# Start-up loads on the sync queue, RMS-norm matmuls placed inside the second projection unit, post-norm scaling shared with GpSimd, and output drained by halves

A Trainium2 kernel in raw Bass, reviewed for correctness before it was run.

## The reference

~~~python
import math
import jax, jax.numpy as jnp
from jax import lax
import numpy as np
D_MODEL = 1024
BATCH = 1
SEQ = 512
DEPTH = 2
DEC_BATCH = 1
DEC_SEQ = 64
PAST_LEN = 256
CHUNK = 64
N_MEM = 256
HEAD_DIM = 64
SB_HEADS = 8
SB_WIDTH = SB_HEADS * HEAD_DIM
CONV_WIDTH = 256
CONV_K = 3
HG_HEADS = 4
HG_WIDTH = HG_HEADS * HEAD_DIM
MIX_WIDTH = SB_WIDTH + CONV_WIDTH + HG_WIDTH
MEM_HEADS = 4
MEM_HEAD_DIM = D_MODEL // MEM_HEADS
D_FF = 2816
Q_BLOCK = 128
N_SUBLAYERS = 4
EPS = 1e-6
F_FLOOR = 1e-30
IN_SPLITS = (SB_WIDTH,) * 3 + (CONV_WIDTH,) * 3 + (HG_WIDTH,) * 4
IN_WIDTH = sum(IN_SPLITS)
IN_OFFSETS = tuple(int(o) for o in np.cumsum(IN_SPLITS)[:-1])
kernel_name = "hybrid_stream_sb_conv_hgrn2_step"
def rmsnorm(x, g):
    xf = x.astype(jnp.float32)
    y = xf * lax.rsqrt(jnp.mean(xf * xf, axis=-1, keepdims=True) + EPS)
    return (y * g.astype(jnp.float32)).astype(x.dtype)
def swiglu(h, w_gu, w_down):
    gate, up = jnp.split(h @ w_gu, 2, axis=-1)
    return (jax.nn.silu(gate) * up) @ w_down
def _sb_block(q, k, v, q_pos0):
    scale = 1.0 / math.sqrt(q.shape[-1])
    z = jnp.einsum('bthd,bshd->bhts', q, k).astype(jnp.float32) * scale
    t_pos = q_pos0 + jnp.arange(q.shape[1])
    s_pos = jnp.arange(k.shape[1])
    mask = s_pos[None, :] < t_pos[:, None]
    log_keep = jnp.where(mask, jax.nn.log_sigmoid(-z), 0.0)
    log_rest = lax.cumsum(log_keep, axis=3, reverse=True) - log_keep
    w = jnp.where(mask, jnp.exp(jnp.where(mask, jax.nn.log_sigmoid(z) + log_rest, 0.0)), 0.0)
    return jnp.einsum('bhts,bshd->bthd', w.astype(v.dtype), v)
def stick_breaking_attention(q, k, v, q_pos0):
    tq = q.shape[1]
    outs = []
    for start in range(0, tq, Q_BLOCK):
        stop = min(start + Q_BLOCK, tq)
        k_end = q_pos0 + stop
        outs.append(_sb_block(q[:, start:stop], k[:, :k_end], v[:, :k_end], q_pos0 + start))
    return jnp.concatenate(outs, axis=1) if len(outs) > 1 else outs[0]
def causal_short_conv(u, past, w):
    t = u.shape[1]
    full = jnp.concatenate([past, u], axis=1)
    y = full[:, 0:t] * w[0]
    for j in range(1, CONV_K):
        y = y + full[:, j:j + t] * w[j]
    return y, full[:, t:]
def hgrn_lower_bounds(logits):
    p = jax.nn.softmax(logits.astype(jnp.float32), axis=0)
    return jnp.cumsum(p, axis=0) - p[0:1]
def hgrn2_recurrence(q, log_f, k, v, s0):
    b_sz, t, h, _ = q.shape
    dv = v.shape[-1]
    pad = (-t) % CHUNK
    n = (t + pad) // CHUNK
    def blocks(a):
        a = jnp.pad(a.astype(jnp.float32), ((0, 0), (0, pad), (0, 0), (0, 0)))
        return a.reshape(b_sz, n, CHUNK, h, a.shape[-1]).transpose(1, 0, 3, 2, 4)
    causal = jnp.tril(jnp.ones((CHUNK, CHUNK), dtype=bool))[:, :, None]
    def step(s, blk):
        qc, gc, kc, vc = blk
        b = jnp.cumsum(gc, axis=2)
        inter = jnp.einsum('bhtk,bhkv->bhtv', qc * jnp.exp(b), s)
        diff = b[:, :, :, None, :] - b[:, :, None, :, :]
        decay = jnp.where(causal, jnp.exp(jnp.where(causal, diff, 0.0)), 0.0)
        scores = jnp.einsum('bhtsk,bhsk->bhts', qc[:, :, :, None, :] * decay, kc)
        o = inter + jnp.einsum('bhts,bhsv->bhtv', scores, vc)
        b_last = b[:, :, -1:, :]
        s = jnp.exp(b_last[:, :, 0, :])[..., None] * s + jnp.einsum('bhsk,bhsv->bhkv', kc * jnp.exp(b_last - b), vc)
        return s, o
    s, o = lax.scan(step, s0.astype(jnp.float32), (blocks(q), blocks(log_f), blocks(k), blocks(v)))
    o = o.transpose(1, 0, 3, 2, 4).reshape(b_sz, n * CHUNK, h, dv)[:, :t]
    return o.astype(v.dtype), s
def memory_kv(mem, g, w_k, w_v):
    b_sz, n, _ = mem.shape
    m = rmsnorm(mem, g)
    k = (m @ w_k).reshape(b_sz, n, MEM_HEADS, MEM_HEAD_DIM)
    v = (m @ w_v).reshape(b_sz, n, MEM_HEADS, MEM_HEAD_DIM)
    return k, v
def memory_attention(h, mem_k, mem_v, w_q, w_o):
    b_sz, t, _ = h.shape
    q = (h @ w_q).reshape(b_sz, t, MEM_HEADS, MEM_HEAD_DIM)
    s = jnp.einsum('bthd,bnhd->bhtn', q, mem_k).astype(jnp.float32) / math.sqrt(MEM_HEAD_DIM)
    p = jax.nn.softmax(s, axis=-1).astype(mem_v.dtype)
    o = jnp.einsum('bhtn,bnhd->bthd', p, mem_v).reshape(b_sz, t, D_MODEL)
    return o @ w_o
def trunk(x, q_pos0, sb_k_past, sb_v_past, conv_past, hg_past, mem_k, mem_v, params):
    (norm_pre, norm_post, ffn1_gu, ffn1_down, w_in, conv_w, hg_lb, hg_norm, w_out,
     w_mq, w_mo, ffn2_gu, ffn2_down) = params
    b_sz, t, _ = x.shape
    lb_all = hgrn_lower_bounds(hg_lb)
    new_k, new_v, new_conv, new_hg = [], [], [], []
    for l in range(DEPTH):
        h = rmsnorm(x, norm_pre[l, 0])
        x = x + 0.5 * rmsnorm(swiglu(h, ffn1_gu[l], ffn1_down[l]), norm_post[l, 0])
        h = rmsnorm(x, norm_pre[l, 1])
        sb_q, sb_k, sb_v, cv_b, cv_c, cv_h, hg_q, hg_f, hg_i, hg_g = jnp.split(h @ w_in[l], IN_OFFSETS, axis=-1)
        k_l = sb_k.reshape(b_sz, t, SB_HEADS, HEAD_DIM)
        v_l = sb_v.reshape(b_sz, t, SB_HEADS, HEAD_DIM)
        sb_out = stick_breaking_attention(
            sb_q.reshape(b_sz, t, SB_HEADS, HEAD_DIM),
            jnp.concatenate([sb_k_past[l], k_l], axis=1),
            jnp.concatenate([sb_v_past[l], v_l], axis=1), q_pos0).reshape(b_sz, t, SB_WIDTH)
        conv_y, conv_state = causal_short_conv(cv_c * cv_h, conv_past[l], conv_w[l])
        conv_out = cv_b * conv_y
        lb = lb_all[l]
        a = hg_f.astype(jnp.float32)
        f = lb + (1.0 - lb) * jax.nn.sigmoid(a)
        log_f = jnp.log(jnp.maximum(f, F_FLOOR))
        k_hg = (1.0 - lb) * jax.nn.sigmoid(-a)
        o_hg, s_hg = hgrn2_recurrence(
            hg_q.reshape(b_sz, t, HG_HEADS, HEAD_DIM), log_f.reshape(b_sz, t, HG_HEADS, HEAD_DIM),
            k_hg.reshape(b_sz, t, HG_HEADS, HEAD_DIM), hg_i.reshape(b_sz, t, HG_HEADS, HEAD_DIM), hg_past[l])
        o_hg = rmsnorm(o_hg, hg_norm[l].reshape(HG_HEADS, HEAD_DIM)).reshape(b_sz, t, HG_WIDTH) * jax.nn.silu(hg_g)
        mix = jnp.concatenate([sb_out, conv_out, o_hg], axis=-1) @ w_out[l]
        x = x + rmsnorm(mix, norm_post[l, 1])
        h = rmsnorm(x, norm_pre[l, 2])
        x = x + rmsnorm(memory_attention(h, mem_k[l], mem_v[l], w_mq[l], w_mo[l]), norm_post[l, 2])
        h = rmsnorm(x, norm_pre[l, 3])
        x = x + 0.5 * rmsnorm(swiglu(h, ffn2_gu[l], ffn2_down[l]), norm_post[l, 3])
        new_k.append(k_l)
        new_v.append(v_l)
        new_conv.append(conv_state)
        new_hg.append(s_hg.astype(x.dtype))
    return x, jnp.stack(new_k), jnp.stack(new_v), jnp.stack(new_conv), jnp.stack(new_hg)
def setup_inputs(seed: int = 0) -> dict:
    key = jax.random.key(seed)
    ks = jax.random.split(key, 32)
    f32 = jnp.float32
    def nrm(k, shape, scale=1.0):
        return jax.random.normal(k, shape, f32) * scale
    def wt(k, shape, fan_in):
        return jax.random.normal(k, shape, f32) * fan_in ** -0.5
    def gain(k, shape):
        return 1.0 + 0.01 * jax.random.normal(k, shape, f32)
    return {
        "x_prompt": nrm(ks[0], (BATCH, SEQ, D_MODEL)),
        "x_sample": nrm(ks[1], (DEC_BATCH, DEC_SEQ, D_MODEL)),
        "mem_prompt": nrm(ks[2], (BATCH, N_MEM, D_MODEL)),
        "cache_sb_k": nrm(ks[3], (DEPTH, DEC_BATCH, PAST_LEN, SB_HEADS, HEAD_DIM)),
        "cache_sb_v": nrm(ks[4], (DEPTH, DEC_BATCH, PAST_LEN, SB_HEADS, HEAD_DIM)),
        "cache_mem_k": nrm(ks[5], (DEPTH, DEC_BATCH, N_MEM, MEM_HEADS, MEM_HEAD_DIM)),
        "cache_mem_v": nrm(ks[6], (DEPTH, DEC_BATCH, N_MEM, MEM_HEADS, MEM_HEAD_DIM)),
        "state_conv": nrm(ks[7], (DEPTH, DEC_BATCH, CONV_K - 1, CONV_WIDTH)),
        "state_hgrn": nrm(ks[8], (DEPTH, DEC_BATCH, HG_HEADS, HEAD_DIM, HEAD_DIM), 0.5),
        "norm_pre": gain(ks[9], (DEPTH, N_SUBLAYERS, D_MODEL)),
        "norm_post": gain(ks[10], (DEPTH, N_SUBLAYERS, D_MODEL)),
        "ffn1_gu": wt(ks[11], (DEPTH, D_MODEL, 2 * D_FF), D_MODEL),
        "ffn1_down": wt(ks[12], (DEPTH, D_FF, D_MODEL), D_FF),
        "w_in": wt(ks[13], (DEPTH, D_MODEL, IN_WIDTH), D_MODEL),
        "conv_w": wt(ks[14], (DEPTH, CONV_K, CONV_WIDTH), CONV_K),
        "hg_lb": nrm(ks[15], (DEPTH, HG_WIDTH), 0.1),
        "hg_norm": gain(ks[16], (DEPTH, HG_WIDTH)),
        "w_out": wt(ks[17], (DEPTH, MIX_WIDTH, D_MODEL), MIX_WIDTH),
        "mem_norm": gain(ks[18], (DEPTH, D_MODEL)),
        "w_mk": wt(ks[19], (DEPTH, D_MODEL, D_MODEL), D_MODEL),
        "w_mv": wt(ks[20], (DEPTH, D_MODEL, D_MODEL), D_MODEL),
        "w_mq": wt(ks[21], (DEPTH, D_MODEL, D_MODEL), D_MODEL),
        "w_mo": wt(ks[22], (DEPTH, D_MODEL, D_MODEL), D_MODEL),
        "ffn2_gu": wt(ks[23], (DEPTH, D_MODEL, 2 * D_FF), D_MODEL),
        "ffn2_down": wt(ks[24], (DEPTH, D_FF, D_MODEL), D_FF),
    }
def reference(x_prompt, x_sample, mem_prompt, cache_sb_k, cache_sb_v, cache_mem_k, cache_mem_v,
              state_conv, state_hgrn, norm_pre, norm_post, ffn1_gu, ffn1_down, w_in, conv_w, hg_lb,
              hg_norm, w_out, mem_norm, w_mk, w_mv, w_mq, w_mo, ffn2_gu, ffn2_down):
    params = (norm_pre, norm_post, ffn1_gu, ffn1_down, w_in, conv_w, hg_lb, hg_norm, w_out,
              w_mq, w_mo, ffn2_gu, ffn2_down)
    mem_kv_p = [memory_kv(mem_prompt, mem_norm[l], w_mk[l], w_mv[l]) for l in range(DEPTH)]
    mem_k_p = jnp.stack([kv[0] for kv in mem_kv_p])
    mem_v_p = jnp.stack([kv[1] for kv in mem_kv_p])
    b_p = x_prompt.shape[0]
    dt = x_prompt.dtype
    empty_kv = jnp.zeros((DEPTH, b_p, 0, SB_HEADS, HEAD_DIM), dt)
    conv0 = jnp.zeros((DEPTH, b_p, CONV_K - 1, CONV_WIDTH), dt)
    hg0 = jnp.zeros((DEPTH, b_p, HG_HEADS, HEAD_DIM, HEAD_DIM), jnp.float32)
    y_prompt, sb_k_p, sb_v_p, conv_p, hg_p = trunk(
        x_prompt, 0, empty_kv, empty_kv, conv0, hg0, mem_k_p, mem_v_p, params)
    y_sample, sb_k_s, sb_v_s, conv_s, hg_s = trunk(
        x_sample, cache_sb_k.shape[2], cache_sb_k, cache_sb_v, state_conv, state_hgrn,
        cache_mem_k, cache_mem_v, params)
    return (y_prompt, y_sample, sb_k_p, sb_v_p, conv_p, hg_p, mem_k_p, mem_v_p,
            sb_k_s, sb_v_s, conv_s, hg_s)
_drawn_inputs = setup_inputs
def setup_inputs(seed=0):
    import zlib
    import numpy as np
    out = dict(_drawn_inputs(seed))
    spreads = {}
    factors = {'norm_post': 3.597, 'hg_norm': 8.0, 'mem_norm': 4.87, 'cache_sb_k': 3.784}
    for name, (base, spread) in spreads.items():
        noise = np.random.default_rng([zlib.crc32(name.encode()), seed]).standard_normal(out[name].shape)
        drawn = base * np.exp(spread * noise) if base else spread * noise
        out[name] = __import__('jax').numpy.asarray(drawn.astype(out[name].dtype))
    for name, factor in factors.items():
        out[name] = (out[name] * factor).astype(out[name].dtype)
    return out
~~~

## The kernel before

This version passed the check below.

Parts that the change does not touch are left out, as marked.

~~~python
from contextlib import ExitStack
import concourse.bass as bass
from concourse import mybir
F32 = mybir.dt.float32
F32R = mybir.dt.float32r
BF16 = mybir.dt.bfloat16
U8 = mybir.dt.uint8
ALU = mybir.AluOpType
ACT = mybir.ActivationFunctionType
AX = mybir.AxisListType
P = 128
D = 1024
DEPTH = 2
KD = D // P
SEQ, DEC, PAST, NMEM = 512, 64, 256, 256
T = SEQ + DEC
HT = T // 2
FF = 2816
KF = FF // P
KU = KF // 2
SBH, HD = 8, 64
NCH = SEQ // P
EPS = 1e-6
F_FLOOR = 1e-30
NEG = -1e30
LN_SPLIT = 2.0 ** -60
MH, MHD = 4, 256
Q0, B0, HQ0, K0, C0, HF0, H0, HG0, V0, HI0 = 0, 4, 6, 8, 12, 14, 16, 18, 20, 24
IN_PLACE = ([HQ0, HQ0 + 1, HF0, HF0 + 1, HI0, HI0 + 1, HG0, HG0 + 1]
            + [Q0 + i for i in range(4)] + [K0 + i for i in range(4)] + [V0 + i for i in range(4)]
            + [B0, B0 + 1, C0, C0 + 1, H0, H0 + 1])
NHG = 8
NIN = len(IN_PLACE)
PHASES = [("F1", 2 * KF, KD), ("D1", 2 * KD, KU), ("IN", NIN, KD), ("OUT", KD, KD), ("MK", KD, KD),
          ("MVQ", 2 * KD, KD), ("MO", KD, KD), ("F2", 2 * KF, KD), ("D2", 2 * KD, KU)]
UNITS = sum(n for _, n, _ in PHASES)
TILES = {"F1": 2 * KF, "D1": KD, "IN": NIN, "OUT": KD, "MK": 0, "MVQ": KD, "MO": KD, "F2": 2 * KF, "D2": KD}
NT = sum(TILES.values())
Z_OFF = [0, SEQ, 2 * SEQ, 2 * SEQ - P]
ZW = 2 * SEQ + 2 * P
SW = SBH // 2 * DEC
LEVELS = 7
U_SIG, U_FORGET, U_LN, U_SCAN, U_GATE, U_ITOK, U_DIAG = 4, 5, 6, 7, 8, 9, 10
U_LEV = 8
U_KEND = U_LEV + LEVELS + 1
U_QDEC = U_KEND + 1
U_KTOK = U_KEND + 2
U_OUT = U_KTOK + 1
U_SQ, U_NORM = U_OUT + NCH, U_OUT + NCH + 1
def unit_base(l, phase):
    names = [p[0] for p in PHASES]
    return l * UNITS + sum(n for _, n, _ in PHASES[:names.index(phase)])
def tile_base(l, phase):
    names = [p[0] for p in PHASES]
    return l * NT + sum(TILES[n] for n in names[:names.index(phase)])
# ... lines 56 to 61 left out
def hybrid_trunk(nc, i, o):
    ctx = ExitStack()
    with ctx:
# ... lines 65 to 67 left out
        H = KD * T
# ... lines 69 to 71 left out
        G = H + 2 * KD * T
# ... lines 73 to 111 left out
        W = G + 2 * KF * T
# ... lines 113 to 115 left out
        M = W + 6 * KU * P
# ... lines 117 to 132 left out
        negb = place("negb", [P, P], BF16, m0 + 1208)
        ident, ntri, nones, ones, bones = (cst[:, n, :] for n in range(5))
        eps = small[:, 0:1]
        lbv = small[:, 1:5]
# ... lines 137 to 144 left out
        PS = ctx.enter_context(nc.psum_tensor("PS", [P, 8, 512], F32))
        BK = [PS[:, n, :] for n in range(8)]
        PX = [PS[:, 2 * n:2 * n + 2, :] for n in range(2)]
        PL = [PS[:, 4 + 2 * n:6 + 2 * n, :] for n in range(2)]
        PAIR = PX + PL
        SET = [PS[:, 3 * n:3 * n + 3, :].rearrange("p b t -> p (b t)") for n in range(2)]
        def sem(name):
            return ctx.enter_context(nc.semaphore(name))
        cst_l = sem("cst_loaded")
        xin_l = sem("x_loaded")
        w_l = [sem(f"w_loaded{s}") for s in range(2)]
        whi_r, wlo_r = sem("w_hi_ready"), sem("w_lo_ready")
        unit_d = sem("unit_products_done")
        tile_e = sem("psum_tile_emptied")
        mkv_e = sem("memory_tile_emptied")
        sq_r, acc_r, ms_r, rs_r, mt_r, y0_r, rt_r, bc_d = (sem(n) for n in ("square_ready", "squares_added", "mean_square_ready",
                                                            "rinv_ready", "mean_squares_by_token", "root_estimated", "root_refined", "rinv_spread"))
        x_r, hi_r, lo_r, y_r = sem("x_ready"), sem("h_hi_ready"), sem("h_lo_ready"), sem("y_scaled")
        xt_d = sem("x_transposed")
        par_d, par_r = sem("gains_transposed"), sem("gains_ready")
        sg_r, ut_r, pr_r, ahi_r, alo_r = (sem(n) for n in ("silu_ready", "up_ready", "inner_ready",
                                                                 "a_hi_ready", "a_lo_ready"))
        dch, ach, pch = sem("vector_step"), sem("scalar_step"), sem("pool_step")
        cache_l, conv_l = sem("caches_loaded"), sem("conv_state_loaded")
        tp_d, tp_e = sem("token_major_done"), sem("token_major_emptied")
        kout_s = sem("k_rows_stored")
        mixst_s = sem("mix_outputs_stored")
# ... lines 172 to 196 left out
        gpost = lambda l, n, k: par[:, 64 + (l * 4 + n) * 8 + k:64 + (l * 4 + n) * 8 + k + 1]
        gmem = lambda l, k: par[:, 128 + l * 8 + k:129 + l * 8 + k]
        cw = lambda l, j, c: par[:, 144 + l * 6 + j * 2 + c:145 + l * 6 + j * 2 + c]
        gh = lambda l, c: par[:, 160 + l * 2 + c:161 + l * 2 + c]
        added = lambda n: (2 * KD - 3) * (n // 2) + (KD - 1) * (n % 2)
        def part(ap, n, second):
            w = 1 << n
            c0 = w // 2 * second
            if n < LEVELS:
                return ap[:, :, :].rearrange("p c (n w) -> p (c n) w", w=w)[:, :, c0:c0 + w // 2]
            return ap[:, :, 0:SEQ].rearrange("p c (n w) -> p c n w", w=w)[:, :, :, c0:c0 + w // 2]
        flat = lambda pair: pair.rearrange("p b t -> p (b t)")
        halves = lambda ap: ap.rearrange("p (h t) -> p h t", h=2)
        POST = {"D1": 0, "OUT": 1, "MO": 2, "D2": 3}
        NU = DEPTH * UNITS
        NXA = NCH + 1
        rows = lambda b: P if b < NCH else DEC
        NJ = 2 + SBH
        block = ctx.enter_context(nc.Block())
        @block.sync
        def _(sp):
            def view(w):
                return w.rearrange("(k p) m -> p k m", p=P)
            def stream(a, n, kt, src):
                def load(r, s):
                    sp.dma_start(raw[:, s, 0:kt * P].rearrange("p (k m) -> p k m", k=kt), src(r, s)).then_inc(w_l[s], 16)
                first = 0
                if a == 0:
                    load(0, 0)
                    load(0, 1)
                    first = 1
                with sp.Fori(first, n // 2) as r:
                    for s in range(2):
                        sp.wait_ge(wlo_r, r * 2 + (a + s - 1))
                        load(r, s)
            for l in range(DEPTH):
                for f, (pu, pd, gu, dn) in enumerate((("F1", "D1", i["ffn1_gu"], i["ffn1_down"]),
                                                      ("F2", "D2", i["ffn2_gu"], i["ffn2_down"]))):
                    if f == 1:
                        for ph, w in (("IN", "w_in"), ("OUT", "w_out"), ("MK", "w_mk"), ("MVQ", "w_mv"), ("MO", "w_mo")):
                            v = view(i[w][l])
                            if ph == "IN":
                                a = unit_base(l, ph)
                                c0 = (NIN - NHG) * P
                                stream(a, NHG, KD, lambda r, s, v=v: v[:, :, bass.ds(r * 256 + (c0 + s * P), P)])
                                stream(a + NHG, NIN - NHG, KD, lambda r, s, v=v: v[:, :, bass.ds(r * 256 + s * P, P)])
                                continue
# ... lines 244 to 248 left out
                    v = view(gu[l])
                    stream(unit_base(l, pu), 2 * KF, KD, lambda r, s, v=v: v[:, :, bass.ds(r * P + s * FF, P)])
                    v = view(dn[l])
                    stream(unit_base(l, pd), 2 * KD, KU, lambda r, s, v=v: v[:, s * KU:(s + 1) * KU, bass.ds(r * P, P)])
        @block.tensor
        def _(pe):
            mm = nc.tensor.matmul
            def products(s, kt, out, lhs, rhs, first, last):
                n = 0
                for k in range(kt):
                    for a, b in ((0, 0), (0, 1), (1, 0)):
                        m = mm(out, lhs(a, k), rhs(b, k), start=(first and n == 0), stop=(last and n == 3 * kt - 1))
                        n += 1
                return m
            wt = lambda s: (lambda part, k: (w_hi, w_lo)[part][:, s, k * P:(k + 1) * P])
            def unit(u, s, hi, lo, kt=KD, k0=0, first=True, last=True, slot=None, gate=None, middle=None):
                pe.wait_ge(wlo_r, u + 1)
                slot = s if slot is None else slot
                n = 0
                for k in range(kt):
                    if gate:
                        gate(k)
                    if middle and k in middle:
                        middle[k]()
                    for a, b in ((0, 0), (0, 1), (1, 0)):
                        for h in range(2):
                            m = mm(PL[slot][:, h, 0:HT], wt(s)(a, k), (hi, lo)[b][:, k0 + k, h * HT:(h + 1) * HT],
                                   start=(first and n == 0), stop=(last and n == 3 * kt - 1))
                        n += 1
                m.then_inc(unit_d, 1)
            def mean_square(n):
                pe.wait_ge(acc_r, added(n + 1))
                if n:
                    pe.wait_ge(rs_r, n)
                parts = [acc[:, :]]
                if n % 2:
                    parts.append(sq[:, ((KD - 1) * (n + 1) - 1) % 2, :])
                for part in parts:
                    if part is not parts[0]:
                        pe.wait_ge(sq_r, KD * (n + 1))
                    for b in range(NXA):
                        c0 = b * P if b < NCH else T - P
                        m = mm(PX[0][:, 1, 504 + b:505 + b], part[:, c0:c0 + P], ones[:, 0:1], start=(b == 0 and part is parts[0]),
                               stop=(part is parts[-1]), skip_group_check=True)
                m.then_inc(ms_r, 1)
            def spread(n):
                pe.wait_ge(rt_r, n + 1)
                for b in range(NXA):
                    r0 = P - rows(b)
                    m = mm(PX[0][:, b // NCH, (b % NCH) * P:(b % NCH) * P + rows(b)], rtok[r0:P, b:b + 1].broadcast_to([rows(b), P]),
                           cst[r0:P, 0, r0:P], start=True, stop=True, skip_group_check=True)
                m.then_inc(bc_d, 1)
            def h_gate(pn):
                def gate(k):
                    pe.wait_ge(hi_r, KD * pn + k + 1)
                    pe.wait_ge(lo_r, KD * pn + k + 1)
                return gate
            def ffn(l, pu, pd, pn, f):
                a, t = unit_base(l, pu), tile_base(l, pu)
                for s in range(2):
                    if t + s >= 2:
                        pe.wait_ge(tile_e, t + s - 1)
                    unit(a + s, s, h_hi, h_lo, gate=h_gate(pn) if s == 0 else None)
                    if s == 0:
                        mean_square(2 * pn)
                    else:
                        spread(2 * pn)
                with pe.Fori(1, KF) as r:
                    for s in range(2):
                        pe.wait_ge(tile_e, r * 2 + (t + s - 1))
                        unit(r * 2 + (a + s), s, h_hi, h_lo)
                b, t = unit_base(l, pd), tile_base(l, pd)
                for m in range(KD):
                    pe.wait_ge(tile_e, t + m - 1)
                    for s in range(2):
                        if m == 0:
                            pe.wait_ge(alo_r, KF * f + (KU if s == 0 else KF))
                            pe.wait_ge(ahi_r, KF * f + (KU if s == 0 else KF))
                        unit(b + 2 * m + s, s, a_hi, a_lo, kt=KU, k0=s * KU, first=(s == 0), last=(s == 1), slot=m % 2)
                mean_square(2 * pn + 1)
                spread(2 * pn + 1)
            pe.wait_ge(cst_l, 16 * 8)
            nc.tensor.transpose(BK[0][:, 0:P], gst1[:, :], ident)
            nc.tensor.transpose(BK[1][:, 0:36], gst2[0:36, :], cst[0:36, 0, 0:36]).then_inc(par_d, 1)
            pe.wait_ge(xin_l, 32)
            for k in range(KD):
                if k >= 2:
                    pe.wait_ge(x_r, k - 1)
                for b in range(NXA):
                    m = nc.tensor.transpose(PL[k % 2][:, b // NCH, (b % NCH) * P:(b % NCH) * P + rows(b)],
                                            xtok[0:rows(b), b, k * P:(k + 1) * P], cst[0:rows(b), 0, 0:rows(b)])
                m.then_inc(xt_d, 1)
            for l in range(DEPTH):
                if l == 0:
                    pe.wait_ge(x_r, KD)
                ffn(l, "F1", "D1", 4 * l, 2 * l)
                pn = 4 * l + 1
                a, t = unit_base(l, "IN"), tile_base(l, "IN")
                for s in range(2):
                    pe.wait_ge(tile_e, t + s - 1)
                    unit(a + s, s, h_hi, h_lo, gate=h_gate(pn) if s == 0 else None)
                    if s == 0:
                        mean_square(2 * pn)
                    else:
                        spread(2 * pn)
                with pe.Fori(1, NHG // 2) as r:
                    for s in range(2):
                        pe.wait_ge(tile_e, r * 2 + (t + s - 1))
                        unit(r * 2 + (a + s), s, h_hi, h_lo)
                def i_rows():
                    pe.wait_ge(tile_e, t + NHG)
                    pe.wait_ge(rs_r, 2 * pn + 1)
                    for b in range(NXA):
                        for q in range(2):
# ... lines 363 to 429 left out
                for m in range(NHG, NIN):
# ... lines 431 to 442 left out
                    elif m == U_NORM:
                        beside[6] = head_squares
                    pe.wait_ge(tile_e, t + m - 1)
                    unit(a + m, m % 2, h_hi, h_lo, middle=beside)
                pe.wait_ge(tile_e, t + NIN)
                pe.wait_ge(hu_r, l + 1)
                def rows_of(n, bank, first):
# ... lines 450 to 557 left out
                for m in range(KD):
                    pe.wait_ge(tile_e, t + m - 1)
                    unit(a + m, m % 2, mix_hi, mix_lo)
                mean_square(2 * pn + 1)
# ... lines 562 to 572 left out
                pe.wait_ge(mlo_r, 4 * (l + 1))
                pe.wait_ge(tile_e, t + KD)
                def memory_unit(u, n):
                    pe.wait_ge(wlo_r, u + 1)
                    s = u % 2
                    products(s, KD, PL[s][:, 0, 0:NMEM], wt(s), lambda part, k: (m_hi, m_lo)[part][:, k, :], True, True).then_inc(unit_d, 1)
                a = unit_base(l, "MK")
                for m in range(KD):
# ... lines 581 to 585 left out
                for m in range(KD):
# ... lines 587 to 591 left out
                    if m:
                        pe.wait_ge(tile_e, t + m)
                    unit(a + 2 * m + 1, 1, h_hi, h_lo, gate=h_gate(pn) if m == 0 else None)
                    if m == 0:
# ... lines 596 to 614 left out
                pe.wait_ge(kr_e, 8 * (l + 1))
                pe.wait_ge(tile_e, t + KD)
                pe.wait_ge(rs_r, 2 * pn + 1)
                def x_scores(b):
                    nt, c0 = rows(b), b * P
# ... lines 620 to 644 left out
                for n in range(8):
# ... lines 646 to 654 left out
                    m.then_inc(xa_d, 1)
                a, t = unit_base(l, "MO"), tile_base(l, "MO")
                pe.wait_ge(xalo_r, 8 * (l + 1))
                for m in range(KD):
                    if m >= 2:
                        pe.wait_ge(tile_e, t + m - 1)
                    unit(a + m, m % 2, xo_hi, xo_lo)
                mean_square(2 * pn + 1)
                spread(2 * pn + 1)
                ffn(l, "F2", "D2", 4 * l + 3, 2 * l + 1)
            pe.wait_ge(x_r, KD * (4 * DEPTH + 1))
            for n in range(2 * NXA):
                b, half = n // 2, n % 2
                if n >= 4:
                    pe.wait_ge(yt_e, n - 3)
                if n == 0:
                    pe.wait_ge(rs_r, 8 * DEPTH)
                for q in range(4):
                    m = nc.tensor.transpose(BK[n % 4][0:rows(b), q * P:(q + 1) * P], x[:, 4 * half + q, b * P:b * P + rows(b)], ident)
                m.then_inc(yt_d, 1)
        @block.scalar
        def _(act):
            A = nc.scalar.activation
# ... lines 678 to 682 left out
            def split(u, s, words, wait=True):
                act.wait_ge(w_l[s], u * 8 + (16 - 8 * s))
                A(w_hi[:, s, 0:words], raw[:, s, 0:words], ACT.Copy).then_inc(whi_r, 1)
            def step(u, pn=None):
                act.wait_ge(unit_d, u)
                if pn is not None:
                    post_square(pn, KD - 1)
                if u + 1 < NU:
# ... lines 691 to 704 left out
            def pre_piece(pn, k):
                act.wait_ge(x_r, KD * pn + k + 1)
                l, n = pn // 4, pn % 4
                A(h_hi[:, k, :], x[:, k, :], ACT.Copy, scale=gpre(l, n, k)).then_inc(hi_r, 1)
                A(square_to(2 * pn, k), x[:, k, :], ACT.Square).then_inc(sq_r, 1)
            def root(n):
# ... lines 711 to 713 left out
                act.wait_ge(bc_d, n + 1)
                A(rinv[:, :], PX[0][:, :, :].rearrange("p h t -> p (h t)")[:, 0:T], ACT.Copy).then_inc(rs_r, 1)
            def post_square(pn, m):
                A(halves(square_to(2 * pn + 1, m)), PL[m % 2][:, :, 0:HT], ACT.Square).then_inc(sq_r, 1)
            def ffn(l, pu, pd, pn, f):
                a = unit_base(l, pu)
                def first(r, words, norm=False):
# ... lines 721 to 723 left out
                    if norm:
                        root(2 * pn)
                        nc.scalar.preload_act_table_set("silu_and_others")
                    act.wait_ge(tile_e, r * 2 + (tile_base(l, pu) + 1))
                    A(sg[:, :], gt[:, :], ACT.Silu).then_inc(sg_r, 1)
                def second(r, words):
# ... lines 730 to 743 left out
                for u in range(b + 1, b + 2 * KD + 1):
                    step(u, pn if u == b + 2 * KD else None)
                    if (u - b) % 2 == 0 and u < b + 2 * KD:
                        post_square(pn, (u - b) // 2 - 1)
                act.wait_ge(tile_e, tile_base(l, pd))
                root(2 * pn + 1)
            nc.scalar.preload_act_table_set("natural_log_exp_and_others")
# ... lines 751 to 756 left out
            for l in range(DEPTH):
# ... lines 758 to 762 left out
                for u in range(a + 1, a + NIN + 1):
# ... lines 764 to 767 left out
                    if m == U_SIG:
                        act.wait_ge(tile_e, tile_base(l, "IN") + 4)
                        hf = proj[:, HF0:HF0 + 2, :]
                        A(kf[:, :, :], hf, ACT.Sigmoid, scale=-1.0).then_inc(sig_r, 1)
# ... lines 772 to 777 left out
                    if m == U_GATE:
                        act.wait_ge(tile_e, tile_base(l, "IN") + NHG)
                        gate = proj[:, HG0:HG0 + 2, :]
                        A(gate, gate, ACT.Silu).then_inc(sig_r, 1)
                        nc.scalar.preload_act_table_set("natural_log_exp_and_others")
                    if m == U_ITOK:
# ... lines 784 to 877 left out
                for m in range(KD):
                    step(a + m + 1, pn if m == KD - 1 else None)
                    if m < KD - 1:
                        post_square(pn, m)
                act.wait_ge(tile_e, tile_base(l, "OUT"))
                root(2 * pn + 1)
                for n in range(4):
# ... lines 885 to 925 left out
                for n in range(8):
                    act.wait_ge(xa_d, 8 * l + n + 1)
                    A(xo_hi[:, n, 0:SEQ], PL[n % 2][:, 0, :], ACT.Copy).then_inc(xahi_r, 1)
                    A(xo_hi[:, n, SEQ:T], PL[n % 2][:, 1, 0:DEC], ACT.Copy).then_inc(xahi_r, 1)
                a = unit_base(l, "MO")
                for m in range(KD):
                    step(a + m + 1, pn if m == KD - 1 else None)
                    if m < KD - 1:
                        post_square(pn, m)
                act.wait_ge(tile_e, tile_base(l, "MO"))
                root(2 * pn + 1)
                for k in range(KD):
                    pre_piece(4 * l + 3, k)
                ffn(l, "F2", "D2", 4 * l + 3, 2 * l + 1)
                if l + 1 < DEPTH:
                    for k in range(KD):
                        pre_piece(4 * l + 4, k)
            for n in range(2 * NXA):
                b, half = n // 2, n % 2
                act.wait_ge(yt_d, n + 1)
                A(xtok[0:rows(b), b, half * 512:(half + 1) * 512], BK[n % 4][0:rows(b), :], ACT.Copy).then_inc(yt_e, 1)
        @block.vector
        def _(v):
            TT, TS, STT = nc.vector.tensor_tensor, nc.vector.tensor_scalar, nc.vector.scalar_tensor_tensor
            chain = [0]
            def link(ins):
                chain[0] += 1
                ins.then_inc(dch, 1)
                v.wait_ge(dch, chain[0])
            f32 = lambda ap: ap.bitcast(F32)
            def split(u, s, words):
                v.wait_ge(whi_r, u + 1)
# ... lines 958 to 962 left out
            def h_lo_piece(pn, k):
                v.wait_ge(hi_r, KD * pn + k + 1)
                STT(h_lo[:, k, :], x[:, k, :], gpre(pn // 4, pn % 4, k), f32(h_hi[:, k, :]), ALU.mult, ALU.subtract).then_inc(lo_r, 1)
            def root(n):
                v.wait_ge(ms_r, n + 1)
                TS(mtk, PX[0][:, 1, 504:504 + NXA], 1.0 / D, EPS, ALU.mult, ALU.add).then_inc(mt_r, 1)
                v.wait_ge(y0_r, n + 1)
                link(TT(ntk, rtok, rtok, ALU.mult))
                link(TT(ntk, ntk, mtk, ALU.mult))
                link(TS(ntk, ntk, -0.5, 1.5, ALU.mult, ALU.add))
                TT(rtok, rtok, ntk, ALU.mult).then_inc(rt_r, 1)
                v.wait_ge(rs_r, n + 1)
            def y_tile(l, pn, m):
                v.wait_ge(sq_r, KD * (2 * pn + 1) + m + 1)
                TS(halves(y[:, m, :]), PL[m % 2][:, :, 0:HT], gpost(l, pn % 4, m), None, ALU.mult).then_inc(tile_e, 1)
            def update(pn, k, weight):
                TT(y[:, k, :], y[:, k, :], rinv[:, :], ALU.mult).then_inc(y_r, 1)
                v.wait_ge(y_r, KD * pn + k + 1)
                STT(x[:, k, :], y[:, k, :], weight, x[:, k, :], ALU.mult, ALU.add).then_inc(x_r, 1)
            def ffn(l, pu, pd, pn, f):
                a = unit_base(l, pu)
                def pair(r, words, norm=False):
                    v.wait_ge(unit_d, r * 2 + (a + 1))
                    split(r * 2 + (a + 2), 0, words)
                    if norm:
                        root(2 * pn)
                    TT(halves(gt[:, :]), PL[0][:, :, 0:HT], halves(rinv[:, :]), ALU.mult).then_inc(tile_e, 1)
                    v.wait_ge(unit_d, r * 2 + (a + 2))
                    split(r * 2 + (a + 3), 1, words)
                    TT(halves(ut[:, :]), PL[1][:, :, 0:HT], halves(rinv[:, :]), ALU.mult).then_inc(tile_e, 1)
                    v.wait_ge(tile_e, r * 2 + (tile_base(l, pu) + 2))
                    v.wait_ge(sg_r, r + (KF * f + 1))
                    TT(ut[:, :], ut[:, :], sg[:, :], ALU.mult).then_inc(pr_r, 1)
# ... lines 996 to 1032 left out
            for k in range(KD):
                v.wait_ge(xt_d, k + 1)
                link(nc.vector.tensor_copy(x[:, k, 0:SEQ], PL[k % 2][:, 0, :]))
                nc.vector.tensor_copy(x[:, k, SEQ:T], PL[k % 2][:, 1, 0:DEC]).then_inc(x_r, 1)
            for k in range(KD):
                h_lo_piece(0, k)
            for l in range(DEPTH):
# ... lines 1040 to 1049 left out
                def forget():
# ... lines 1051 to 1057 left out
                    link(TS(hQK[1][:, :, :], bt, LN_SPLIT, None, ALU.min))
                    TS(bt, bt, LN_SPLIT, None, ALU.max).then_inc(f_r, 1)
                def scan():
                    v.wait_ge(ln_r, 2 * (l + 1))
# ... lines 1062 to 1114 left out
                for m in range(NIN):
# ... lines 1116 to 1119 left out
                    STT(halves(proj[:, place_, :]), PL[m % 2][:, :, 0:HT], 0.125 if Q0 <= place_ < Q0 + 4 else 1.0, halves(rinv[:, :]),
                        ALU.mult, ALU.mult).then_inc(tile_e, 1)
                    if m == U_FORGET:
                        forget()
# ... lines 1124 to 1148 left out
                    if m == U_NORM:
# ... lines 1150 to 1152 left out
                        ins.then_inc(hu_r, 1)
                v.wait_ge(tile_e, tile_base(l, "IN") + NIN)
                v.wait_ge(conv_l, 16 * 2 * (l + 1))
                for c in range(2):
# ... lines 1157 to 1247 left out
                for m in range(KD):
                    step(a + 2 * m + 1)
                    step(a + 2 * m + 2)
                    if m == 0:
                        root(2 * pn)
                    TT(halves(qx[:, m, :]), PL[1][:, :, 0:HT], halves(rinv[:, :]), ALU.mult).then_inc(tile_e, 1)
                def x_max(b):
                    nt, c0 = rows(b), 4 * (b % 2)
                    v.wait_ge(xs_d, NXA * l + b + 1)
                    link(nc.vector.tensor_reduce(mx[0:nt, c0:c0 + 4],
                                                 PL[b % 2][0:nt, :, :].rearrange("p a (q n) -> p (a q) n", q=2), AX.X, ALU.max))
                    TS(mx[0:nt, c0:c0 + 4], mx[0:nt, c0:c0 + 4], -1.0 / 16.0, None, ALU.mult).then_inc(mx_r, 1)
                def x_norm(b):
                    nt, c0 = rows(b), 4 * (b % 2)
                    v.wait_ge(xe_r, 4 * (NXA * l + b + 1))
                    link(nc.vector.reciprocal(rrec[0:nt, c0:c0 + 4], rsum[0:nt, c0:c0 + 4]))
                    for h in range(MH):
                        TS(pr[b % 2][0:nt, h, :], pr[b % 2][0:nt, h, :], rrec[0:nt, c0 + h:c0 + h + 1], None, ALU.mult).then_inc(pn_r, 1)
                x_max(0)
                for b in range(NXA):
# ... lines 1268 to 1283 left out
                h_lo_piece(pn + 1, KD - 1)
                ffn(l, "F2", "D2", 4 * l + 3, 2 * l + 1)
                for k in range(KD):
                    update(4 * l + 3, k, 0.5)
                    if k and l + 1 < DEPTH:
                        h_lo_piece(4 * l + 4, k - 1)
                if l + 1 < DEPTH:
                    h_lo_piece(4 * l + 4, KD - 1)
        @block.gpsimd
        def _(pool):
            def add_squares(n):
                for k in range(1, KD - n % 2):
                    c = (KD - 1) * n + k - 1
                    pool.wait_ge(sq_r, KD * n + k + 1)
                    if k > 1:
                        pool.wait_ge(acc_r, added(n) + k - 1)
                    nc.gpsimd.tensor_tensor(acc[:, :], acc[:, :], sq[:, c % 2, :], ALU.add).then_inc(acc_r, 1)
            dma = pool.dma_start
            dma(cst[:, :, :], i["cf"].rearrange("n p m -> p n m")).then_inc(cst_l, 16)
            dma(lst[:, :, :], i["lm"].rearrange("n p m -> p n m")).then_inc(cst_l, 16)
            dma(gst1[0:64, :], i["norm_pre"].rearrange("l n (k p) -> (l n k) p", p=P)).then_inc(cst_l, 16)
            dma(gst1[64:128, :], i["norm_post"].rearrange("l n (k p) -> (l n k) p", p=P)).then_inc(cst_l, 16)
            dma(gst2[0:16, :], i["mem_norm"].rearrange("l (k p) -> (l k) p", p=P)).then_inc(cst_l, 16)
            dma(gst2[16:28, :], i["conv_w"].rearrange("l j (k p) -> (l j k) p", p=P)).then_inc(cst_l, 16)
            dma(gst2[28:32, :], i["hg_lb"].rearrange("l (k p) -> (l k) p", p=P)).then_inc(cst_l, 16)
            dma(gst2[32:36, :], i["hg_norm"].rearrange("l (k p) -> (l k) p", p=P)).then_inc(cst_l, 16)
            dma(xtok[:, 0:NCH, :], i["x_prompt"][0].rearrange("(b p) d -> p b d", p=P)).then_inc(xin_l, 16)
            dma(xtok[0:DEC, NCH, :], i["x_sample"][0]).then_inc(xin_l, 16)
            add_squares(0)
            for l in range(DEPTH):
                add_squares(8 * l + 1)
                add_squares(8 * l + 2)
                pool.wait_ge(tile_e, tile_base(l, "IN"))
                dma(st_s[:, :, :], i["state_hgrn"][l, 0].rearrange("(j e) k v -> (e k) j v", j=2)).then_inc(s0_l, 16)
                pool.wait_ge(hs_r, NXA * (l + 1))
                pool.wait_ge(ho_e, NXA * (l + 1))
                dma(kpast_tok[:, :, :], i["cache_sb_k"][l, 0].rearrange("(b p) h d -> p b (h d)", p=P)).then_inc(cache_l, 16)
                dma(vpast[:, :, :], i["cache_sb_v"][l, 0].rearrange("(b p) h d -> p b (h d)", p=P)).then_inc(cache_l, 16)
                pool.wait_ge(unit_d, unit_base(l, "IN") + NIN)
                for c in range(2):
                    with nc.allow_non_contiguous_dma(reason="two rows of the convolution's state, feature-major"):
                        dma(cu[:, c, SEQ + 2:SEQ + 4], i["state_conv"][l, 0][:, c * P:(c + 1) * P].rearrange("r p -> p r")).then_inc(conv_l, 16)
                dma(o["hg_p"][l, 0].rearrange("(j e) k v -> (e k) j v", j=2), st_p[:, :, :]).then_inc(hst_s, 16)
                dma(o["hg_s"][l, 0].rearrange("(j e) k v -> (e k) j v", j=2), st_s[:, :, :]).then_inc(hst_s, 16)
                pool.wait_ge(tp_e, 12 * l + NXA)
                dma(o["sb_k_p"][l, 0].rearrange("(b p) h d -> p b (h d)", p=P), ktok[:, 0:NCH, :]).then_inc(kout_s, 16)
                dma(o["sb_k_s"][l, 0].rearrange("p h d -> p (h d)"), ktok[0:DEC, NCH, :]).then_inc(kout_s, 16)
                pool.wait_ge(cu_r, 2 * (l + 1))
                for c in range(2):
                    with nc.allow_non_contiguous_dma(reason="two rows of the convolution's state, feature-major"):
                        dma(o["conv_p"][l, 0][:, c * P:(c + 1) * P].rearrange("r p -> p r"), cu[:, c, SEQ:SEQ + 2]).then_inc(mixst_s, 16)
                        dma(o["conv_s"][l, 0][:, c * P:(c + 1) * P].rearrange("r p -> p r"), cu[:, c, T + 2:T + 4]).then_inc(mixst_s, 16)
                pool.wait_ge(tp_e, 12 * (l + 1))
                dma(o["sb_v_p"][l, 0].rearrange("(b p) h d -> p b (h d)", p=P), vtok[:, 0:NCH, :]).then_inc(y_s, 16)
                dma(o["sb_v_s"][l, 0].rearrange("p h d -> p (h d)"), vtok[0:DEC, NCH, :]).then_inc(y_s, 16)
                pool.wait_ge(avlo_r, NJ * (l + 1))
                pool.wait_ge(avhi_r, NJ * (l + 1))
                pool.wait_ge(mixlo_r, 4 * (l + 1))
                pool.wait_ge(y_s, 48 * l + 32)
                dma(mtok[:, :, :], i["mem_prompt"][0].rearrange("(b p) d -> p b d", p=P)).then_inc(mem_l, 16)
                dma(mv_s[:, :, :], i["cache_mem_v"][l, 0].rearrange("(b p) h d -> p b (h d)", p=P)).then_inc(cv_l, 16)
                add_squares(8 * l + 3)
                pool.wait_ge(mt_d, 4 * (l + 1))
                dma(mtok[:, :, :], i["cache_mem_k"][l, 0].rearrange("(b p) h d -> p b (h d)", p=P)).then_inc(ck_l, 16)
                add_squares(8 * l + 4)
                pool.wait_ge(kr_e, 8 * (l + 1))
                dma(o["mem_v"][l, 0].rearrange("(b p) h d -> p b (h d)", p=P), mv_p[:, :, :]).then_inc(y_s, 16)
                dma(o["mem_k"][l, 0].rearrange("(b p) h d -> p b (h d)", p=P), mtok[:, :, :]).then_inc(kr_s, 16)
                add_squares(8 * l + 5)
                pool.wait_ge(y_s, 48 * (l + 1))
                pool.wait_ge(kr_s, 16 * (l + 1))
                add_squares(8 * l + 6)
                add_squares(8 * l + 7)
                if l + 1 < DEPTH:
                    add_squares(8 * l + 8)
            pool.wait_ge(yt_e, 2 * NXA)
            dma(o["y_p"][0].rearrange("(b p) d -> p b d", p=P), xtok[:, 0:NCH, :]).then_inc(y_s, 16)
            dma(o["y_s"][0], xtok[0:DEC, NCH, :]).then_inc(y_s, 16)
            pool.wait_ge(y_s, 48 * DEPTH + 32)
            pool.wait_ge(kout_s, 32 * DEPTH)
            pool.wait_ge(mixst_s, 64 * DEPTH)
            pool.wait_ge(hst_s, 32 * DEPTH)
            pool.wait_ge(kr_s, 16 * DEPTH)
_INS = ["x_prompt", "x_sample", "mem_prompt", "cache_sb_k", "cache_sb_v", "cache_mem_k", "cache_mem_v", "state_conv",
        "state_hgrn", "norm_pre", "norm_post", "ffn1_gu", "ffn1_down", "w_in", "conv_w", "hg_lb", "hg_norm", "w_out",
        "mem_norm", "w_mk", "w_mv", "w_mq", "w_mo", "ffn2_gu", "ffn2_down"]
_OUTS = [("y_p", (1, SEQ, D)), ("y_s", (1, DEC, D)),
         ("sb_k_p", (DEPTH, 1, SEQ, SBH, HD)), ("sb_v_p", (DEPTH, 1, SEQ, SBH, HD)),
         ("conv_p", (DEPTH, 1, 2, 256)), ("hg_p", (DEPTH, 1, 4, 64, 64)),
         ("mem_k", (DEPTH, 1, NMEM, MH, MHD)), ("mem_v", (DEPTH, 1, NMEM, MH, MHD)),
         ("sb_k_s", (DEPTH, 1, DEC, SBH, HD)), ("sb_v_s", (DEPTH, 1, DEC, SBH, HD)),
         ("conv_s", (DEPTH, 1, 2, 256)), ("hg_s", (DEPTH, 1, 4, 64, 64))]
def constants():
    import numpy as np
    s, t = np.arange(P)[:, None], np.arange(P)[None, :]
    cf = np.stack([s == t, -1.0 * (s >= t), -np.ones((P, P)), np.ones((P, P)), s // 64 == t // 64]).astype(np.float32)
    lm = np.stack([((s ^ t) >> (n - 1) == 1) & (t > s) for n in range(1, LEVELS + 1)]
                  + [NEG * (t <= s)]).astype(np.float32)
    return cf, lm
def kernel(**inputs):
    import numpy as _np
# ... lines 1385 to 1391 left out
    for name, a in given.items():
        arrays[f"in_{name}_dram"] = a
        ins[name] = nc.dram_tensor(f"in_{name}_dram", a.shape, _mybir.dt.from_np(a.dtype), kind="ExternalInput").ap()
    for n, (name, shape) in enumerate(_OUTS):
        outs[name] = nc.dram_tensor(f"out_{n}_dram", shape, _mybir.dt.from_np(_np.dtype("float32")), kind="ExternalOutput").ap()
# ... lines 1397 to 1400 left out
~~~

## The change

The change shortens the serial stretches around each norm and at both ends of the kernel. Constants and x arrive through the sync queue in four column chunks, so transposes can begin after the first chunk. The mean-square and spread matmuls run inside the second unit of a phase, and a unit asks for `h_lo` only at the product that reads it. GpSimd scales the odd y tiles while VectorE scales the even ones, and the final transposes and stores go out one half of the features at a time.

~~~diff
--- before.py
+++ after.py
@@ -150,17 +150,19 @@
         SET = [PS[:, 3 * n:3 * n + 3, :].rearrange("p b t -> p (b t)") for n in range(2)]
         def sem(name):
             return ctx.enter_context(nc.semaphore(name))
         cst_l = sem("cst_loaded")
-        xin_l = sem("x_loaded")
+        id_l = sem("constants_loaded")
+        xin_l = [sem(f"x_loaded{c}") for c in range(4)]
         w_l = [sem(f"w_loaded{s}") for s in range(2)]
         whi_r, wlo_r = sem("w_hi_ready"), sem("w_lo_ready")
         unit_d = sem("unit_products_done")
         tile_e = sem("psum_tile_emptied")
         mkv_e = sem("memory_tile_emptied")
         sq_r, acc_r, ms_r, rs_r, mt_r, y0_r, rt_r, bc_d = (sem(n) for n in ("square_ready", "squares_added", "mean_square_ready",
                                                             "rinv_ready", "mean_squares_by_token", "root_estimated", "root_refined", "rinv_spread"))
-        x_r, hi_r, lo_r, y_r = sem("x_ready"), sem("h_hi_ready"), sem("h_lo_ready"), sem("y_scaled")
+        x_r, hi_r, lo_r = sem("x_ready"), sem("h_hi_ready"), sem("h_lo_ready")
+        y_r, yp_r = sem("even_y_scaled"), sem("odd_y_scaled")
         xt_d = sem("x_transposed")
         par_d, par_r = sem("gains_transposed"), sem("gains_ready")
         sg_r, ut_r, pr_r, ahi_r, alo_r = (sem(n) for n in ("silu_ready", "up_ready", "inner_ready",
                                                                  "a_hi_ready", "a_lo_ready"))
@@ -216,8 +218,13 @@
         @block.sync
         def _(sp):
             def view(w):
                 return w.rearrange("(k p) m -> p k m", p=P)
+            sp.dma_start(cst[:, :, :], i["cf"].rearrange("n p m -> p n m")).then_inc(id_l, 16)
+            for c in range(4):
+                cols = slice(c * 256, (c + 1) * 256)
+                sp.dma_start(xtok[:, 0:NCH, cols], i["x_prompt"][0].rearrange("(b p) d -> p b d", p=P)[:, :, cols]).then_inc(xin_l[c], 16)
+                sp.dma_start(xtok[0:DEC, NCH, cols], i["x_sample"][0][:, cols]).then_inc(xin_l[c], 16)
             def stream(a, n, kt, src):
                 def load(r, s):
                     sp.dma_start(raw[:, s, 0:kt * P].rearrange("p (k m) -> p k m", k=kt), src(r, s)).then_inc(w_l[s], 16)
                 first = 0
@@ -266,12 +273,14 @@
                 slot = s if slot is None else slot
                 n = 0
                 for k in range(kt):
                     if gate:
-                        gate(k)
+                        gate(hi_r, k)
                     if middle and k in middle:
                         middle[k]()
-                    for a, b in ((0, 0), (0, 1), (1, 0)):
+                    for a, b in ((0, 0), (1, 0), (0, 1)):
+                        if gate and b:
+                            gate(lo_r, k)
                         for h in range(2):
                             m = mm(PL[slot][:, h, 0:HT], wt(s)(a, k), (hi, lo)[b][:, k0 + k, h * HT:(h + 1) * HT],
                                    start=(first and n == 0), stop=(last and n == 3 * kt - 1))
                         n += 1
@@ -298,22 +307,19 @@
                     m = mm(PX[0][:, b // NCH, (b % NCH) * P:(b % NCH) * P + rows(b)], rtok[r0:P, b:b + 1].broadcast_to([rows(b), P]),
                            cst[r0:P, 0, r0:P], start=True, stop=True, skip_group_check=True)
                 m.then_inc(bc_d, 1)
             def h_gate(pn):
-                def gate(k):
-                    pe.wait_ge(hi_r, KD * pn + k + 1)
-                    pe.wait_ge(lo_r, KD * pn + k + 1)
+                def gate(ready, k):
+                    pe.wait_ge(ready, KD * pn + k + 1)
                 return gate
+            def norm_beside(pn):
+                return {1: lambda: mean_square(2 * pn), 6: lambda: spread(2 * pn)}
             def ffn(l, pu, pd, pn, f):
                 a, t = unit_base(l, pu), tile_base(l, pu)
                 for s in range(2):
                     if t + s >= 2:
                         pe.wait_ge(tile_e, t + s - 1)
-                    unit(a + s, s, h_hi, h_lo, gate=h_gate(pn) if s == 0 else None)
-                    if s == 0:
-                        mean_square(2 * pn)
-                    else:
-                        spread(2 * pn)
+                    unit(a + s, s, h_hi, h_lo, gate=h_gate(pn) if s == 0 else None, middle=norm_beside(pn) if s else None)
                 with pe.Fori(1, KF) as r:
                     for s in range(2):
                         pe.wait_ge(tile_e, r * 2 + (t + s - 1))
                         unit(r * 2 + (a + s), s, h_hi, h_lo)
@@ -326,13 +332,14 @@
                             pe.wait_ge(ahi_r, KF * f + (KU if s == 0 else KF))
                         unit(b + 2 * m + s, s, a_hi, a_lo, kt=KU, k0=s * KU, first=(s == 0), last=(s == 1), slot=m % 2)
                 mean_square(2 * pn + 1)
                 spread(2 * pn + 1)
-            pe.wait_ge(cst_l, 16 * 8)
+            pe.wait_ge(id_l, 16)
+            pe.wait_ge(cst_l, 16 * 7)
             nc.tensor.transpose(BK[0][:, 0:P], gst1[:, :], ident)
             nc.tensor.transpose(BK[1][:, 0:36], gst2[0:36, :], cst[0:36, 0, 0:36]).then_inc(par_d, 1)
-            pe.wait_ge(xin_l, 32)
             for k in range(KD):
+                pe.wait_ge(xin_l[k // 2], 32)
                 if k >= 2:
                     pe.wait_ge(x_r, k - 1)
                 for b in range(NXA):
                     m = nc.tensor.transpose(PL[k % 2][:, b // NCH, (b % NCH) * P:(b % NCH) * P + rows(b)],
@@ -345,13 +352,9 @@
                 pn = 4 * l + 1
                 a, t = unit_base(l, "IN"), tile_base(l, "IN")
                 for s in range(2):
                     pe.wait_ge(tile_e, t + s - 1)
-                    unit(a + s, s, h_hi, h_lo, gate=h_gate(pn) if s == 0 else None)
-                    if s == 0:
-                        mean_square(2 * pn)
-                    else:
-                        spread(2 * pn)
+                    unit(a + s, s, h_hi, h_lo, gate=h_gate(pn) if s == 0 else None, middle=norm_beside(pn) if s else None)
                 with pe.Fori(1, NHG // 2) as r:
                     for s in range(2):
                         pe.wait_ge(tile_e, r * 2 + (t + s - 1))
                         unit(r * 2 + (a + s), s, h_hi, h_lo)
@@ -661,11 +664,11 @@
                     unit(a + m, m % 2, xo_hi, xo_lo)
                 mean_square(2 * pn + 1)
                 spread(2 * pn + 1)
                 ffn(l, "F2", "D2", 4 * l + 3, 2 * l + 1)
-            pe.wait_ge(x_r, KD * (4 * DEPTH + 1))
             for n in range(2 * NXA):
-                b, half = n // 2, n % 2
+                half, b = n // NXA, n % NXA
+                pe.wait_ge(x_r, KD * 4 * DEPTH + 4 * (half + 1))
                 if n >= 4:
                     pe.wait_ge(yt_e, n - 3)
                 if n == 0:
                     pe.wait_ge(rs_r, 8 * DEPTH)
@@ -940,9 +943,9 @@
                 if l + 1 < DEPTH:
                     for k in range(KD):
                         pre_piece(4 * l + 4, k)
             for n in range(2 * NXA):
-                b, half = n // 2, n % 2
+                half, b = n // NXA, n % NXA
                 act.wait_ge(yt_d, n + 1)
                 A(xtok[0:rows(b), b, half * 512:(half + 1) * 512], BK[n % 4][0:rows(b), :], ACT.Copy).then_inc(yt_e, 1)
         @block.vector
         def _(v):
@@ -975,10 +978,13 @@
             def y_tile(l, pn, m):
                 v.wait_ge(sq_r, KD * (2 * pn + 1) + m + 1)
                 TS(halves(y[:, m, :]), PL[m % 2][:, :, 0:HT], gpost(l, pn % 4, m), None, ALU.mult).then_inc(tile_e, 1)
             def update(pn, k, weight):
-                TT(y[:, k, :], y[:, k, :], rinv[:, :], ALU.mult).then_inc(y_r, 1)
-                v.wait_ge(y_r, KD * pn + k + 1)
+                if k % 2 == 0:
+                    TT(y[:, k, :], y[:, k, :], rinv[:, :], ALU.mult).then_inc(y_r, 1)
+                    v.wait_ge(y_r, KD // 2 * pn + k // 2 + 1)
+                else:
+                    v.wait_ge(yp_r, KD // 2 * pn + k // 2 + 1)
                 STT(x[:, k, :], y[:, k, :], weight, x[:, k, :], ALU.mult, ALU.add).then_inc(x_r, 1)
             def ffn(l, pu, pd, pn, f):
                 a = unit_base(l, pu)
                 def pair(r, words, norm=False):
@@ -1297,22 +1303,26 @@
                     pool.wait_ge(sq_r, KD * n + k + 1)
                     if k > 1:
                         pool.wait_ge(acc_r, added(n) + k - 1)
                     nc.gpsimd.tensor_tensor(acc[:, :], acc[:, :], sq[:, c % 2, :], ALU.add).then_inc(acc_r, 1)
+            def scale_odd(l, phase):
+                pn = 4 * l + POST[phase]
+                pool.wait_ge(tile_e, tile_base(l, phase) + KD)
+                pool.wait_ge(rs_r, 2 * pn + 2)
+                for k in range(1, KD, 2):
+                    nc.gpsimd.tensor_tensor(y[:, k, :], y[:, k, :], rinv[:, :], ALU.mult).then_inc(yp_r, 1)
             dma = pool.dma_start
-            dma(cst[:, :, :], i["cf"].rearrange("n p m -> p n m")).then_inc(cst_l, 16)
             dma(lst[:, :, :], i["lm"].rearrange("n p m -> p n m")).then_inc(cst_l, 16)
             dma(gst1[0:64, :], i["norm_pre"].rearrange("l n (k p) -> (l n k) p", p=P)).then_inc(cst_l, 16)
             dma(gst1[64:128, :], i["norm_post"].rearrange("l n (k p) -> (l n k) p", p=P)).then_inc(cst_l, 16)
             dma(gst2[0:16, :], i["mem_norm"].rearrange("l (k p) -> (l k) p", p=P)).then_inc(cst_l, 16)
             dma(gst2[16:28, :], i["conv_w"].rearrange("l j (k p) -> (l j k) p", p=P)).then_inc(cst_l, 16)
             dma(gst2[28:32, :], i["hg_lb"].rearrange("l (k p) -> (l k) p", p=P)).then_inc(cst_l, 16)
             dma(gst2[32:36, :], i["hg_norm"].rearrange("l (k p) -> (l k) p", p=P)).then_inc(cst_l, 16)
-            dma(xtok[:, 0:NCH, :], i["x_prompt"][0].rearrange("(b p) d -> p b d", p=P)).then_inc(xin_l, 16)
-            dma(xtok[0:DEC, NCH, :], i["x_sample"][0]).then_inc(xin_l, 16)
             add_squares(0)
             for l in range(DEPTH):
                 add_squares(8 * l + 1)
+                scale_odd(l, "D1")
                 add_squares(8 * l + 2)
                 pool.wait_ge(tile_e, tile_base(l, "IN"))
                 dma(st_s[:, :, :], i["state_hgrn"][l, 0].rearrange("(j e) k v -> (e k) j v", j=2)).then_inc(s0_l, 16)
                 pool.wait_ge(hs_r, NXA * (l + 1))
@@ -1342,25 +1352,30 @@
                 pool.wait_ge(y_s, 48 * l + 32)
                 dma(mtok[:, :, :], i["mem_prompt"][0].rearrange("(b p) d -> p b d", p=P)).then_inc(mem_l, 16)
                 dma(mv_s[:, :, :], i["cache_mem_v"][l, 0].rearrange("(b p) h d -> p b (h d)", p=P)).then_inc(cv_l, 16)
                 add_squares(8 * l + 3)
+                scale_odd(l, "OUT")
                 pool.wait_ge(mt_d, 4 * (l + 1))
                 dma(mtok[:, :, :], i["cache_mem_k"][l, 0].rearrange("(b p) h d -> p b (h d)", p=P)).then_inc(ck_l, 16)
                 add_squares(8 * l + 4)
                 pool.wait_ge(kr_e, 8 * (l + 1))
                 dma(o["mem_v"][l, 0].rearrange("(b p) h d -> p b (h d)", p=P), mv_p[:, :, :]).then_inc(y_s, 16)
                 dma(o["mem_k"][l, 0].rearrange("(b p) h d -> p b (h d)", p=P), mtok[:, :, :]).then_inc(kr_s, 16)
                 add_squares(8 * l + 5)
+                scale_odd(l, "MO")
                 pool.wait_ge(y_s, 48 * (l + 1))
                 pool.wait_ge(kr_s, 16 * (l + 1))
                 add_squares(8 * l + 6)
                 add_squares(8 * l + 7)
+                scale_odd(l, "D2")
                 if l + 1 < DEPTH:
                     add_squares(8 * l + 8)
-            pool.wait_ge(yt_e, 2 * NXA)
-            dma(o["y_p"][0].rearrange("(b p) d -> p b d", p=P), xtok[:, 0:NCH, :]).then_inc(y_s, 16)
-            dma(o["y_s"][0], xtok[0:DEC, NCH, :]).then_inc(y_s, 16)
-            pool.wait_ge(y_s, 48 * DEPTH + 32)
+            for half in range(2):
+                cols = slice(half * 512, (half + 1) * 512)
+                pool.wait_ge(yt_e, NXA * (half + 1))
+                dma(o["y_p"][0].rearrange("(b p) d -> p b d", p=P)[:, :, cols], xtok[:, 0:NCH, cols]).then_inc(y_s, 16)
+                dma(o["y_s"][0][:, cols], xtok[0:DEC, NCH, cols]).then_inc(y_s, 16)
+            pool.wait_ge(y_s, 48 * DEPTH + 64)
             pool.wait_ge(kout_s, 32 * DEPTH)
             pool.wait_ge(mixst_s, 64 * DEPTH)
             pool.wait_ge(hst_s, 32 * DEPTH)
             pool.wait_ge(kr_s, 16 * DEPTH)
~~~

## The check

The check is the build for the chip, then a run in the instruction-level simulator with its race detector on. The run must end, and the outputs must be finite and agree with the reference within bounds. The ways it can end:

A. it passes
B. a data race: two accesses to the same memory (SBUF, PSUM or DRAM) that nothing orders, a PSUM bank conflict among them
C. a semaphore race: a wait that different increments can meet, or an increment or clear that is not ordered with a wait and can change what the wait sees
D. deadlock or hang: instructions wait on each other for ever, whether the build finds the cycle, the simulator stops, or the run times out
E. NaN or inf turns up in an output or on the way
F. wrong values: finite, but they differ from the reference by more than the check allows
G. a read of memory that was never written or still holds another tile's data, or an access out of bounds
H. the build refuses the kernel: no space, an operand or instruction that the hardware rules do not allow, or a check of the builder such as low-precision accumulation
I. the chip stops the program with an error

## The review, before the run

**Norm matmuls inside unit a+1 (highest risk).** Before, PE ran unit a, `mean_square`, unit a+1, `spread`. Now `mean_square` sits at k=1 and `spread` at k=6 of unit a+1, so unit a+1 cannot finish until `rt_r` arrives. A cycle appears if the root waits on unit a+1.
- VectorE's `pair` waits `unit_d >= a+1`, which is unit a alone. It then splits a+2 into slot 0, which unit a has freed, and calls `root(2 * pn)`. The wait for a+2 comes later.
- ScalarE's `first` calls `root` before its `tile_e` wait. Its opening lines are not shown, but `second` is the natural place for the a+2 wait.
- The IN loops are partly hidden. A root after the m=0 step fits, because tile 0 needs `rinv`.
- Weights for a+1 are split once unit a-1 ends, so `wlo_r >= a+2` does not depend on the root.
- MVQ, where VectorE takes both steps before its root, does not use `norm_beside`.

**PSUM.** `mean_square` and `spread` write banks 0 and 1; the open group of unit a+1 is in banks 6 and 7. By the Trainium skill's PSUM page, `first_mm` clears bits only in its own bank and quadrants, so the open group survives. `pe.wait_ge(rs_r, n)` still protects the previous `rinv` copy.

**Product order.** (0,0), (1,0), (0,1) still makes three products per k, so the start and stop counts hold. Only b=1 reads `h_lo`, and `gate(lo_r, k)` precedes it. The visible gates all come from `h_gate`, which has the new signature.

**Odd y tiles on GpSimd.**
- Input: the `tile_e` wait at base+KD covers all eight `y_tile` writes. The `rs_r` wait at 2pn+2 covers `rinv`.
- Counts: each pn gives four `y_r` and four `yp_r`. k=0,2,4,6 and k=1,3,5,7 both wait for 4pn+1 to 4pn+4.
- `rinv` reuse: GpSimd's reads reach `yp_r`, then VectorE's STT, `x_r`, the squares and the next root, so the next overwrite is ordered.
- y reuse, including a likely overlay with h: any ScalarE write after `x_r` for piece k follows the STT that waited for that y piece.
- No new cycle: VectorE's own root already needs the same `rs_r`, and `add_squares(2pn+1)` precedes `scale_odd`. In OUT, `scale_odd` stands before the `mt_d` wait and needs nothing issued after it.

**Start-up.** Seven DMAs remain on `cst_l` (112), and `cst` has `id_l`. PE waits for both before `par_d`, so engines ordered behind `par_d` remain covered. A hidden wait for 128 on `cst_l` would hang; none is visible. Each `xin_l[c]` gets 2×16, and chunk c holds pieces 2c and 2c+1, matching `xin_l[k // 2]`.

**Tail.** `x_r` is 64 before the last update, so 68 and 72 mean pieces 0–3 and 0–7. The new order is n = half·5 + b on both PE and ScalarE. The bank wait `yt_e >= n-3` still matches n%4. Stores wait for 5 and 10. `y_s` ends at 96+64=160, as awaited.

**Least trusted place.** ScalarE may now write `xtok` while y pieces 4–7 and `rinv` are still in use. If `xtok` overlaid y, this would race; the placements are hidden. At start-up `h_hi` pieces are written while later columns of `xtok` are still being transposed, so `xtok` cannot lie over `h_hi`. The large a-region, dead by then, is the sensible home. Half-column stores beside writes to the other half touch disjoint bytes.

**Numerics and build.** Only the summation order changes. The GpSimd multiply is plain SBUF fp32 with an existing precedent in `acc`. Five more semaphores fit unless the kernel was already near its limit.

Chances: A 86%, B 5%, C 1%, D 4%, E 0.5%, F 1%, G 1%, H 1%, I 0.5%.

Forecast: A

## The result

The version passed the check.

## Which parts matter

Each of these was run through the same check:

- the change without its part at lines 1346 to 1362 (from `pool.wait_ge(mt_d, 4 * (l + 1))`) of the kernel before: deadlocked ("DeadlockException: Deadlock detected! / simulate(): machine quiescent with 9 timeline(s) still parked — deadlock: /   core 0 I-13988: parked on SemWait { wait: SyncWait { sync_type: semaphore, id: 121, ant_name: Some("x_ready"), wait_mode: sem_ge_imm, wait_value: Some(18), wait_reg: None }, receive_overhead_ns: 8 }")

## Why

The version passed the build, the simulator and the race detector. One run with a part left out bears on the GpSimd scaling.

**Odd y tiles on GpSimd.** `scale_odd` waits `tile_e >= tile_base(l, phase) + KD`, so all eight `y_tile` writes of the phase are done. It also waits `rs_r >= 2 * pn + 2`, so the post-norm `rinv` is in place. Each pn then gives four `yp_r` increments, and `update` at k=1,3,5,7 waits for 4pn+1 to 4pn+4.

The next write of `rinv` needs the next `spread`. That needs the squares of all eight pieces, and each square needs its `x_r`. `x_r` for an odd piece follows its `yp_r` wait, so GpSimd has finished reading `rinv` by then.

**The run with a part left out.** Lines 1346 to 1362 cover the OUT, MO and D2 calls of `scale_odd` and the halved final stores. Without them only the D1 call remains. In layer 0, `x_r` stands at 8 after the load and 16 after D1.

In code order, VectorE's `update(1, 0, ...)` for OUT raises it to 17, and `update(1, 1, ...)` then waits `yp_r >= 5`. GpSimd gave four in D1 and has no OUT call. The next `yp_r` increment would come from layer 1's D1 call.

Before that call GpSimd must pass `add_squares(4)`, whose k=1 step waits `sq_r >= 34`. That square comes from ScalarE's `pre_piece(2, 1)`, which waits `x_r >= 18` just before it. The tool reports a wait on `x_ready` for 18, which is this number. ScalarE therefore waits for VectorE, VectorE for GpSimd, and GpSimd stands behind ScalarE. The message does not name the engine of the printed waiter; `pre_piece` is the visible line that gives 18. The left-out stores lie at the tail, past the stop, so that run does not test them.

**Norm matmuls inside the second unit.** `norm_beside` puts `mean_square` at k=1 and `spread` at k=6 of unit a+1. The `spread` waits for `rt_r`, so no step of the root may need unit a+1. On VectorE, `pair` waits `unit_d >= a+1`, which is unit a, splits a+2, and calls `root(2 * pn)` before waiting for unit a+1. Calling the root after that second wait would have closed a cycle (not run). MVQ, where VectorE takes both steps before its root, is not given `norm_beside` in the change.

The norm products use banks 0 and 1 while unit a+1 is open in banks 6 and 7. The Trainium skill's PSUM page says a first matmul clears bits only in its own bank and quadrants, so the open sum is kept.

**Late gate on `h_lo`.** Only the product with b=1 reads `lo`, and `gate(lo_r, k)` stands before it. The reorder keeps three products per k, so `n == 0` and `n == 3 * kt - 1` still mark the ends.

**Two ends.** Each `xin_l[c]` receives two DMAs, 32 in all, and serves pieces 2c and 2c+1. `cst_l` keeps seven DMAs against `16 * 7`; leaving the wait at eight would have hung (not run). At the tail, waits of 68 and 72 on `x_r` match pieces 0–3 and 0–7, `yt_e` is awaited at 5 and 10, and `y_s` ends at 96 + 64 = 160.

**Not settled.** ScalarE's lines before its `root` call, the rest of the IN loops and the buffer placements are left out above. For those the pass is the only evidence. No run isolates the norm placement, the late gate, the start-up loads or the tail.

## On a chip

The pass does not show whether sharing the scaling gains time on a chip. The Trainium skill's SBUF page says a VectorE instruction with two SBUF inputs contends with a GpSimd instruction that reads SBUF, and that the loser blocks for the whole instruction. VectorE's `TT` and `STT` in `update` and GpSimd's `tensor_tensor` in `scale_odd` are such a pair.

## The review in hindsight

The forecast was right. The deciding step was the search for a cycle through the moved norm matmuls: "VectorE's `pair` waits `unit_d >= a+1`, which is unit a alone." It placed the root before the wait for unit a+1 in VectorE's code order, and it noted that MVQ, which takes both steps first, was not moved.

The count "each pn gives four `y_r` and four `yp_r`" is the one that the run with a part left out bears out. Without the OUT call the count stops at four, the wait for five is never met, and `x_r` sticks at 17.

The review named `xtok` as the least trusted place because the placements are hidden, and it said which overlay would race. The run with the race detector on reported nothing there. It also said plainly that the opening lines of ScalarE's `first` and part of the IN loops were hidden, so its confidence there rested on likelihood. No real flaw shows.

## What to carry to other kernels

When half of a loop's work moves to another engine under its own semaphore, check that the new engine gives its increments in every phase where the consumer waits. In the run with three of the four calls left out, the first phase without its call stopped the whole kernel, one increment past the last one given. Count the totals per phase, and place the new call in the helper engine's in-order program against the waits around it.
